# A change to a kernel

A Trainium2 kernel in Tile. Each change is traced through the code before it is run; then its result is given, and at the end why.

## The inputs

From the reference program:

~~~python
D_MODEL = 1024
BATCH = 1
SEQ = 1024
DEPTH = 2
GRID_W = 64
CTX_LEN = 256
BR_W = 512
D_A = BR_W
N_A = 64
H_A = D_A // N_A
R_DECAY = 64
R_ICLR = 64
GN_EPS = 64e-5
D_B = BR_W
CONV_K = 3
H_C = 4
DH_C = 64
DV_C = 2 * DH_C
D_QC = H_C * 2 * DH_C
D_C = H_C * DV_C
Q_BLOCK = 128
ROPE_BASE = 10000.0
N_BRANCH = 3
RMS_EPS = 1e-6
IN_WIDTHS = (D_A, D_A, D_A, R_DECAY, R_DECAY, R_ICLR, R_ICLR, D_A,
             D_B, D_B, D_B, D_B,
             D_QC, D_QC, D_C, D_C,
             N_BRANCH * D_MODEL)
N_IN = 4 * D_A + 2 * R_DECAY + 2 * R_ICLR + 4 * D_B + 2 * D_QC + 2 * D_C + N_BRANCH * D_MODEL
kernel_name = "hybrid_rwkv7_shortconv_diffattn_prefix_dit"
_drawn_inputs = setup_inputs
def setup_inputs(seed: int = 0) -> dict:
    key = jax.random.key(seed)
    ks = jax.random.split(key, 26)
    L, D = DEPTH, D_MODEL
    def nrm(k, shape, scale):
        return jax.random.normal(k, shape, jnp.float32) * scale
    return {
        "x": nrm(ks[0], (BATCH, SEQ, D), 1.0),
        "c": nrm(ks[1], (BATCH, D), 1.0),
        "ctx": nrm(ks[2], (BATCH, CTX_LEN, D), 1.0),
        "c_ctx": nrm(ks[3], (D,), 1.0),
        "w_mod": nrm(ks[4], (L, D, 3 * D), 0.5 * D ** -0.5),
        "b_mod": nrm(ks[5], (L, 3 * D), 0.02),
        "norm_g": 1.0 + nrm(ks[6], (L, D), 0.02),
        "w_in": nrm(ks[7], (L, D, N_IN), D ** -0.5),
        "decay_w0": jax.random.uniform(ks[8], (L, 2, D_A), jnp.float32, -5.0, 1.0),
        "decay_up": nrm(ks[9], (L, 2, R_DECAY, D_A), 0.1 * R_DECAY ** -0.5),
        "iclr_a0": nrm(ks[10], (L, 2, D_A), 0.5),
        "iclr_up": nrm(ks[11], (L, 2, R_ICLR, D_A), 0.1 * R_ICLR ** -0.5),
        "k_k": 0.85 + nrm(ks[12], (L, D_A), 0.05),
        "k_a": 1.0 + nrm(ks[13], (L, D_A), 0.05),
        "r_k": nrm(ks[14], (L, H_A, N_A), 0.1),
        "gn_g": 1.0 + nrm(ks[15], (L, D_A), 0.02),
        "gn_b": nrm(ks[16], (L, D_A), 0.02),
        "conv_w": nrm(ks[17], (L, CONV_K, D_B), CONV_K ** -0.5),
        "conv_b": nrm(ks[18], (L, D_B), 0.02),
        "qk_norm_g": 1.0 + nrm(ks[19], (L, 2, DH_C), 0.02),
        "lambda_qk": nrm(ks[20], (L, 4, DH_C), 0.1),
        "subln_g": 1.0 + nrm(ks[21], (L, DV_C), 0.02),
        "w_branch": nrm(ks[22], (L, N_BRANCH, BR_W, D), BR_W ** -0.5),
        "w_out": nrm(ks[23], (L, D, D), D ** -0.5),
    }
def setup_inputs(seed=0):
    import zlib
    import numpy as np
    out = dict(_drawn_inputs(seed))
    spreads = {}
    factors = {'norm_g': 4.55,
     'decay_up': 52.409,
     'iclr_up': 7.914,
     'k_k': 59.08,
     'k_a': 37.131,
     'gn_g': 64.0,
     'gn_b': 64.0,
     'conv_b': 43.564,
     'qk_norm_g': 26.201,
     'lambda_qk': 8.0,
     'subln_g': 64.0,
     'iclr_a0': 3.448}
    for name, (base, spread) in spreads.items():
        noise = np.random.default_rng([zlib.crc32(name.encode()), seed]).standard_normal(out[name].shape)
        drawn = base * np.exp(spread * noise) if base else spread * noise
        out[name] = __import__('jax').numpy.asarray(drawn.astype(out[name].dtype))
    for name, factor in factors.items():
        out[name] = (out[name] * factor).astype(out[name].dtype)
    return out
~~~

## The kernel

This version passes the check below. Parts that the changes do not touch are left out, as marked.

~~~python
import math
from contextlib import ExitStack
import concourse.bass as bass
import concourse.tile as tile
from concourse import mybir
from concourse._compat import with_exitstack
F32 = mybir.dt.float32
F32R = mybir.dt.float32r
I32 = mybir.dt.int32
AF = mybir.ActivationFunctionType
ALU = mybir.AluOpType
AX = mybir.AxisListType
PSUM = bass.MemoryType.PSUM
DRAM = bass.MemoryType.DRAM
NL = 2
T = 1280
TL = 1024
GROUPS = {True: [(0, 512), (512, 512), (1024, 256)], False: [(0, 512), (512, 512)]}
KAPPA = math.exp(-0.5)
FTH = 1
B_LW, B_KR, B_V, B_QD, B_KD, B_VD, B_UC, B_GZ, B_ZA, B_ZC, B_G = 0, 1, 5, 7, 9, 11, 13, 17, 21, 23, 25
V_W0, V_A0, V_KK, V_KA, V_RK, V_GG, V_GB, V_CW, V_CB, V_NG, V_BM, V_SG, NV = (
    0, 8, 16, 20, 24, 28, 32, 36, 48, 52, 60, 84, 85)
C_ID, C_BO, C_CM, C_MASK, C_ONE, C_SELB, C_SEL, C_E, C_J, NCONST = (
    0, 128, 256, 384, 512, 544, 672, 674, 930, 1058)
@with_exitstack
def tile_backbone(ctx: ExitStack, tc: tile.TileContext, xT_in, cond_in, w_mod, vecs, w_in, d_up, a_up,
                  qkg, lqk, w_br, w_out, consts, rope, out):
    nc = tc.nc
    te, ve, se, gp, dma = nc.tensor, nc.vector, nc.scalar, nc.gpsimd, nc.sync
    def pool(name, bufs=1, space=None, es=ctx):
        kw = {} if space is None else {"space": space}
        return es.enter_context(tc.tile_pool(name=name, bufs=bufs, **kw))
    const = pool("const")
    small = pool("small")
    big = pool("big")
    wp = pool("wp")
    dr = pool("dr", space=DRAM)
    pjs = [pool("pj", bufs=2, space=PSUM)]
    pjn = [0]
    def pj_tile():
        pjn[0] += 1
        return pjs[pjn[0] // 2 % len(pjs)].tile([128, 512], F32, tag="pj", name="pjt")
    cst = const.tile([128, NCONST], F32, name="cst")
    dma.dma_start(out=cst, in_=consts)
    ident = cst[:, C_ID:C_ID + 128]
    bones = cst[:, C_BO:C_BO + 128]
    cmat = cst[:, C_CM:C_CM + 128]
    mask = cst[:, C_MASK:C_MASK + 128]
    one32 = cst[:, C_ONE:C_ONE + 32]
    selb = cst[:, C_SELB:C_SELB + 128]
    jrev = cst[:, C_J:C_J + 128]
    sel2 = cst[:, C_SEL:C_SEL + 2]
    eye4 = cst[:, C_E:C_E + 256].rearrange("p (i m) -> p i m", m=8)
    eps = const.tile([128, 4], F32, name="eps")
    for i, v in enumerate((1e-6, 1e-12, 64e-5, 0.5)):
        ve.memset(eps[:, i:i + 1], v)
    rst = const.tile([128, 8, 64], F32, name="rst")
    ve.memset(rst, 1.0)
    ve.memset(rst[:, :, 0:1], 0.0)
    sc32 = const.tile([128, 8, 32], F32, name="sc32")
    ve.memset(sc32, 0.0)
    def dtile(shape, name):
        return dr.tile(shape, F32, name=name)
    x_dr = [xT_in] + [[dtile([128, T], f"x{l}_{k}") for k in range(8)] for l in range(1, NL)]
    kr_dr = [dtile([20, 128, 8, 128], f"kr{l}") for l in range(NL)]
    bk_dr = [dtile([20, 128, 8, 128], f"bk{l}") for l in range(NL)]
    v_dr = [[dtile([T, 512], f"v{l}_{d}") for d in range(2)] for l in range(NL)]
    bv_dr = [[dtile([128, T], f"bv{l}_{p}") for p in range(4)] for l in range(NL)]
    q_dr = [[dtile([128, T], f"q{l}_{h}") for h in range(4)] for l in range(NL)]
    k_dr = [[dtile([128, T], f"k{l}_{h}") for h in range(4)] for l in range(NL)]
# ... lines 72 to 77 left out
    o_dr = [[dtile([128, T], f"o{l}_{h}") for h in range(4)] for l in range(NL)]
    hTh = [None]
    hTl = [None]
    def big_pair(nm):
        hi = big.tile([128, 8, T], F32R, tag="bigh", name=nm + "h")
        lo = big.tile([128, 8, T], F32R, tag="bigl", name=nm + "l")
        return hi, lo
    def split(hi, lo, src):
        se.copy(out=hi, in_=src)
        ve.tensor_tensor(out=lo, in0=src, in1=hi, op=ALU.subtract)
    def wblock(src, nk=8):
        res = []
        for q in range(nk // 4):
            raw = wp.tile([128, 4, 256], F32, tag="wraw", name="wraw", bufs=2)
            dma.dma_start(out=raw, in_=src[:, 4 * q:4 * q + 4, :])
            hi = wp.tile([128, 4, 256], F32R, tag="whi", name="whi", bufs=3)
            lo = wp.tile([128, 4, 256], F32R, tag="wlo", name="wlo", bufs=3)
            split(hi, lo, raw)
            res.append((hi, lo))
        return res
    def mm3(ps, terms):
        n = 3 * len(terms)
        c = 0
        for (sh, sl), (mh, ml) in terms:
            for a, b in ((sh, mh), (sh, ml), (sl, mh)):
                te.matmul(out=ps, lhsT=a, rhs=b, start=(c == 0), stop=(c == n - 1))
                c += 1
    def cm_group(w, j, mov, t0, n):
        ps = pj_tile()
        terms = []
        for k in range(4 * len(w)):
            hi, lo = w[k // 4]
            s = slice(128 * j, 128 * j + 128)
            terms.append(((hi[:, k % 4, s], lo[:, k % 4, s]),
                          (mov[0][:, k, t0:t0 + n], mov[1][:, k, t0:t0 + n])))
        mm3(ps[:, :n], terms)
        return ps[:, :n]
    def cm_block(w, j, mov, groups, cb):
        for t0, n in groups:
            cb(cm_group(w, j, mov, t0, n), t0, n)
    def tm_block(w, pairs, cb):
        for i0 in pairs:
            ps = pj_tile().rearrange("p (e f) -> p e f", e=2)
            for e in range(2):
                t0 = (i0 + e) * 128
                terms = []
                for k in range(8):
                    hi, lo = w[k // 4]
                    terms.append(((hTh[0][:, k, t0:t0 + 128], hTl[0][:, k, t0:t0 + 128]),
                                  (hi[:, k % 4, :], lo[:, k % 4, :])))
                mm3(ps[:, e, :], terms)
            cb(ps, i0)
    def rsqrt_to(o, src, scale, ei, tmp):
        se.activation(out=tmp, in_=src, func=AF.Ln, scale=scale, bias=0.0 if ei is None else eps[:, ei:ei + 1])
        se.activation(out=o, in_=tmp, func=AF.Exp, scale=-0.5)
    def newton(rs, x, scale, tmp):
        ve.tensor_tensor(out=tmp, in0=rs, in1=rs, op=ALU.mult)
        ve.scalar_tensor_tensor(out=tmp, in0=x, scalar=-0.5 * scale, in1=tmp, op0=ALU.mult, op1=ALU.mult)
        ve.scalar_tensor_tensor(out=rs, in0=tmp, scalar=1.5, in1=rs, op0=ALU.add, op1=ALU.mult)
    def rsqrt_small(o, x, tmp):
        ve.tensor_scalar(out=tmp.bitcast(I32), in0=x.bitcast(I32), scalar1=1, scalar2=None, op0=ALU.logical_shift_right)
        ve.tensor_scalar(out=o.bitcast(I32), in0=tmp.bitcast(I32), scalar1=-1.0, scalar2=float(0x5f3759df),
                         op0=ALU.mult, op1=ALU.add)
        for _ in range(3):
            newton(o, x, 1.0, tmp)
    ones_t = const.tile([128, 128], F32, name="ones_t")
    ve.memset(ones_t, 1.0)
    cond = const.tile([128, 8, 2], F32, name="cond")
    cth = const.tile([128, 8, 2], F32, name="cth")
    dma.dma_start(out=cond, in_=cond_in)
    se.activation(out=cth, in_=cond, func=AF.Tanh, scale=0.5)
    ve.tensor_scalar(out=cth, in0=cth, scalar1=0.5, scalar2=0.5, op0=ALU.mult, op1=ALU.add)
    ve.tensor_tensor(out=sc32[:, :, 0:2], in0=cth, in1=cond, op=ALU.mult)
    vec, modT, G, up, hv = [], [], [], [], []
    for l in range(NL):
        vec.append(small.tile([128, NV], F32, name=f"vec{l}"))
        dma.dma_start(out=vec[l], in_=vecs[l])
        modT.append(small.tile([128, 24, 2], F32, name=f"modT{l}"))
        G.append(small.tile([128, 8, 2], F32, name=f"G{l}"))
        hv.append(small.tile([128, NV], F32, name=f"hv{l}"))
        ve.tensor_scalar(out=hv[l], in0=vec[l], scalar1=0.5, scalar2=None, op0=ALU.mult)
    def mod_stage(l, blocks):
        for b in blocks:
            ps = pj_tile()
            for q in range(2):
                raw = wp.tile([128, 4, 256], F32, tag="wraw", name="wraw", bufs=2)
                dma.dma_start(out=raw, in_=w_mod[l, b, :, 4 * q:4 * q + 4, :])
                for g in range(4):
                    te.matmul(out=ps[32 * g:32 * g + 32, 0:256], lhsT=sc32[:, 4 * q + g, :], rhs=raw[:, g, :],
                              start=(q == 0), stop=(q == 1), skip_group_check=True)
            mr = small.tile([128, 256], F32, tag="mr", name="mr", bufs=1)
            ve.tensor_copy(out=mr, in_=ps[:, 0:256])
            pm = pj_tile()
            for j in range(2):
                te.matmul(out=pm[:, 2 * j:2 * j + 2], lhsT=mr[:, 128 * j:128 * j + 128], rhs=sel2, start=True, stop=True)
            bm = vec[l][:, V_BM + 2 * b:V_BM + 2 * b + 2].unsqueeze(2).to_broadcast([128, 2, 2])
            m = modT[l][:, 2 * b:2 * b + 2, :]
            ve.tensor_tensor(out=m, in0=pm[:, 0:4].rearrange("p (j c) -> p j c", c=2), in1=bm, op=ALU.add)
            if 4 <= b < 8:
                ng = vec[l][:, V_NG + 2 * b - 8:V_NG + 2 * b - 6].unsqueeze(2).to_broadcast([128, 2, 2])
                ve.scalar_tensor_tensor(out=G[l][:, 2 * b - 8:2 * b - 6, :], in0=m, scalar=1.0, in1=ng, op0=ALU.add,
                                        op1=ALU.mult)
            elif b >= 8:
                ve.tensor_scalar(out=m, in0=m, scalar1=0.5, scalar2=None, op0=ALU.mult)
    def norm_stage(l, xt, xtok0, groups, sp, pps):
        for t0, n in groups:
            ci = 1 if t0 >= TL else 0
            ps = pps.tile([128, 512], F32, tag="st", name="st")
            for k in range(8):
                sq = sp.tile([128, 512], F32, tag="sq", name="sq", bufs=2)
                se.activation(out=sq[:, :n], in_=xt[k][:, t0:t0 + n], func=AF.Square)
                g = k % 4
                te.matmul(out=ps[32 * g:32 * g + 32, :n], lhsT=one32, rhs=sq[:, :n], start=(k < 4), stop=(k >= 4),
                          skip_group_check=True)
            st = sp.tile([128, 512], F32, tag="sts", name="sts", bufs=2)
            ve.tensor_copy(out=st[:, :n], in_=ps[:, :n])
            ps2 = pps.tile([128, 512], F32, tag="st", name="st")
            te.matmul(out=ps2[:, :n], lhsT=selb, rhs=st[:, :n], start=True, stop=True)
            rs = sp.tile([128, 512], F32, tag="rs", name="rs", bufs=2)
            ve.tensor_scalar(out=st[:, :n], in0=ps2[:, :n], scalar1=1.0 / 1024, scalar2=1e-6, op0=ALU.mult, op1=ALU.add)
            t = sp.tile([128, 512], F32, tag="ht", name="ht", bufs=3)
            rsqrt_to(rs[:, :n], st[:, :n], 1.0, None, t[:, :n])
            newton(rs[:, :n], st[:, :n], 1.0, t[:, :n])
            for k in range(8):
                t = sp.tile([128, 512], F32, tag="ht", name="ht", bufs=3)
                ve.scalar_tensor_tensor(out=t[:, :n], in0=xt[k][:, t0:t0 + n], scalar=G[l][:, k, ci:ci + 1],
                                        in1=rs[:, :n], op0=ALU.mult, op1=ALU.mult)
                sh = modT[l][:, k, ci:ci + 1]
                se.activation(out=hTh[0][:, k, t0:t0 + n], in_=t[:, :n], func=AF.Identity, bias=sh)
                ve.scalar_tensor_tensor(out=hTl[0][:, k, t0:t0 + n], in0=t[:, :n], scalar=sh,
                                        in1=hTh[0][:, k, t0:t0 + n], op0=ALU.add, op1=ALU.subtract)
    lam = [None]
    dd_all = [None]
    def proj_stage(l):
        full = l < NL - 1
        gall, gq = GROUPS[True], GROUPS[full]
        tall = list(range(0, 10, 2))
        tq = tall if full else list(range(0, 8, 2))
        hT = (hTh[0], hTl[0])
        es = ExitStack()
        p1 = pool("p1", es=es)
        ps = pool("p1s", bufs=2, space=PSUM, es=es)
        def t512(tag, bufs=2, n=512, dt=F32):
            return p1.tile([128, n], dt, tag=tag, name=tag, bufs=bufs)
        low = [[p1.tile([128, T], F32R, tag=f"low{i}{d}", name=f"low{i}{d}") for d in range(2)] for i in range(2)]
        w = wblock(w_in[l, B_LW])
        for i in range(2):
            def cb_low(p, t0, n):
                tl = t512("sq")
                se.activation(out=tl[:, :n], in_=p, func=AF.Copy if i else AF.Tanh)
                ll = t512("lol", dt=F32R, bufs=1)
                for d in range(2):
                    h = slice(64 * d, 64 * d + 64)
                    o = slice(64 - 64 * d, 128 - 64 * d)
                    se.copy(out=low[i][d][h, t0:t0 + n], in_=tl[h, :n])
                    ve.tensor_tensor(out=ll[h, :n], in0=tl[h, :n], in1=low[i][d][h, t0:t0 + n], op=ALU.subtract)
                    gp.dma_start(out=low[i][d][o, t0:t0 + n], in_=ll[h, :n])
            cm_block(w, i, hT, gall, cb_low)
        oka = p1.tile([128, 4], F32, tag="oka", name="oka")
        ve.tensor_scalar(out=oka, in0=hv[l][:, V_KA:V_KA + 4], scalar1=-1.0, scalar2=1.0, op0=ALU.mult, op1=ALU.add)
        def streams(pr, t0, n, uh, ul, ksb, kk, r):
            nc_ = n // 64
            for d in range(2):
                c0 = (1280 - t0 - n) // 64 if d else (0 if t0 >= TL else 4 + t0 // 64)
                rev = (lambda a: a[:, :n][:, ::-1]) if d else (lambda a: a[:, :n])
                c3 = lambda a: rev(a).rearrange("p (c t) -> p c t", t=64)
                f3 = lambda a: a[:, :n].rearrange("p (c t) -> p c t", t=64)
                tws = []
                for i, o in enumerate((V_W0, V_A0)):
                    pw = ps.tile([128, 512], F32, tag="pw", name="pw")
                    h = slice(64 * d, 64 * d + 64)
                    te.matmul(out=pw[:, :n], lhsT=uh[:, 2 * i + d, :], rhs=low[i][d][:, t0:t0 + n], start=True, stop=False)
                    te.matmul(out=pw[:, :n], lhsT=ul[h, 2 * i + d, :], rhs=low[i][d][h, t0:t0 + n], start=False, stop=True)
                    tw = t512(f"tw{i}", bufs=1)
                    c = o + 4 * d + pr
                    se.activation(out=tw[:, :n], in_=rev(pw), func=AF.Tanh, scale=0.5, bias=hv[l][:, c:c + 1])
                    tws.append(tw)
                tw, ta = tws
                se.activation(out=tw[:, :n], in_=tw[:, :n], func=AF.Identity, scale=0.5, bias=eps[:, 3:4])
                af = t512("af", bufs=1)
                se.activation(out=af[:, :n], in_=ta[:, :n], func=AF.Identity, scale=hv[l][:, V_KA + pr:V_KA + pr + 1],
                              bias=oka[:, pr:pr + 1])
                cs = t512("cs", bufs=1)
                ve.tensor_tensor_scan(out=cs[:, :n], data0=rst.rearrange("p c t -> p (c t)")[:, :n], data1=tw[:, :n],
                                      initial=0.0, op0=ALU.mult, op1=ALU.add)
                ce = p1.tile([128, 8, 65], F32, tag="ce", name="ce", bufs=1)
                gp.memset(ce[:, :, 0:1], 1.0)
                se.activation(out=ce[:, :nc_, 1:65], in_=f3(cs), func=AF.Exp, scale=-KAPPA)
                ic = t512("ic", bufs=1)
                se.activation(out=ic[:, :n], in_=cs[:, :n], func=AF.Exp, scale=KAPPA)
                gp.tensor_copy(out=dd_all[0][:, c0:c0 + nc_, 4 * d + pr], in_=ce[:, :nc_, 64])
                kr = p1.tile([128, 8, 2, 64], F32, tag="kr", name="kr", bufs=1)
                ve.scalar_tensor_tensor(out=kr[:, :nc_, 0, :], in0=c3(kk), scalar=-0.5, in1=ce[:, :nc_, 0:64],
                                        op0=ALU.mult, op1=ALU.mult)
                dst = kr_dr[l][c0:c0 + nc_, :, 4 * d + pr, :].rearrange("c p f -> p c f")
                if r is not None:
                    ve.tensor_tensor(out=kr[:, :nc_, 1, :], in0=c3(r), in1=ce[:, :nc_, 1:65], op=ALU.mult)
                    dma.dma_start(out=dst, in_=kr[:, :nc_].rearrange("p c s t -> p c (s t)"))
                else:
                    dma.dma_start(out=dst[:, :, 0:64], in_=kr[:, :nc_, 0, :])
                bk = p1.tile([128, 8, 2, 64], F32, tag="bkt", name="bkt", bufs=1)
# ... lines 279 to 288 left out
        for b in range(2):
            for pr in (2 * b, 2 * b + 1):
                w = wblock(w_in[l, B_KR + pr])
                uraw = p1.tile([128, 4, 128], F32, tag="uraw", name="uraw")
                for i, src in enumerate((d_up, a_up)):
                    for d in range(2):
                        for h in range(2):
                            dma.dma_start(out=uraw[64 * h:64 * h + 64, 2 * i + d, :],
                                          in_=src[l, 64 * d:64 * d + 64, 128 * pr:128 * pr + 128])
                uh = p1.tile([128, 4, 128], F32R, tag="uh", name="uh", bufs=1)
                ul = p1.tile([128, 4, 128], F32R, tag="ul", name="ul", bufs=1)
                split(uh, ul, uraw)
                bons[pr] = p1.tile([128, T], F32, tag="bon", name="bon", bufs=2)
                for t0, n in gall:
# ... lines 303 to 306 left out
                    sq = t512("sq")
                    se.activation(out=sq[:, :n], in_=p, func=AF.Square, scale=kkc)
                    pss = ps.tile([128, 512], F32, tag="st", name="st")
                    te.matmul(out=pss[:, :n], lhsT=bones, rhs=sq[:, :n], start=True, stop=True)
                    rs = t512("rs", bufs=1)
                    rsqrt_to(rs[:, :n], pss[:, :n], 1.0, 1, sq[:, :n])
                    kk = t512("kk")
                    ve.scalar_tensor_tensor(out=kk[:, :n], in0=ksb[:, :n], scalar=kkc, in1=rs[:, :n],
                                            op0=ALU.mult, op1=ALU.mult)
                    r = None
                    if full or t0 < TL:
                        p = cm_group(w, 1, hT, t0, n)
# ... lines 319 to 323 left out
                        pss = ps.tile([128, 512], F32, tag="st", name="st")
                        te.matmul(out=pss[:, :n], lhsT=bones, rhs=rk[:, :n], start=True, stop=True)
                        se.activation(out=bons[pr][:, t0:t0 + n], in_=pss[:, :n], func=AF.Copy, scale=0.5)
                    streams(pr, t0, n, uh, ul, ksb, kk, r)
            w = wblock(w_in[l, B_V + b])
            for j in range(2):
                pr = 2 * b + j
                def cb_v(p, t0, n):
# ... lines 332 to 337 left out
                    pt = ps.tile([128, 512], F32, tag="tr", name="tr")
                    for c in range(n // 128):
                        te.transpose(out=pt[:, 128 * c:128 * c + 128], in_=vcm[:, 128 * c:128 * c + 128], identity=ident)
                    src = pt
                    for d in range(2):
                        if d:
                            src = ps.tile([128, 512], F32, tag="tr", name="vrev")
                            te.matmul(out=src[:, :n], lhsT=jrev, rhs=vst[:, :n], start=True, stop=True)
                        vst = t512("vst")
                        se.copy(out=vst[:, :n], in_=src[:, :n])
                        for p_ in range(2):
                            dma.dma_start(out=v_dr[l][d][t0:t0 + n, 256 * p_ + 64 * pr:256 * p_ + 64 * pr + 64].rearrange(
# ... lines 350 to 358 left out
        gq_sb = p1.tile([128, 2, 2, 64], F32, tag="gq", name="gq")
        cs_t = p1.tile([128, 2, 10, 64], F32, tag="rope", name="ropet")
        tab = p1.tile([128, 2, 2, 10, 64], F32, tag="tab", name="tab")
# ... lines 362 to 367 left out
        for s, (blk, tl, dst) in enumerate(((B_QD, tq, q_dr[l]), (B_KD, tall, k_dr[l]))):
            for b in range(2):
                w = wblock(w_in[l, blk + b])
                def cb_qk(p, i0):
                    sq = t512("sq")
                    se.activation(out=sq, in_=p.rearrange("p e f -> p (e f)"), func=AF.Square)
                    ss = p1.tile([128, 8, 1], F32, tag="ss", name="ss", bufs=2)
                    ve.tensor_reduce(out=ss, in_=sq.rearrange("p (g d) -> p g d", d=64), axis=AX.X, op=ALU.add)
                    lr = p1.tile([128, 8, 1], F32, tag="lr", name="lr", bufs=2)
                    ve.tensor_scalar(out=ss, in0=ss, scalar1=1.0 / 64, scalar2=1e-6, op0=ALU.mult, op1=ALU.add)
                    rq = p1.tile([128, 8, 1], F32, tag="rq", name="rq", bufs=2)
# ... lines 379 to 393 left out
                    pt = ps.tile([128, 2, 2, 128], F32, tag="tr", name="tr")
# ... lines 395 to 398 left out
                    qt = p1.tile([128, 2, 256], F32, tag="qt", name="qt", bufs=2)
# ... lines 400 to 403 left out
        for b in range(2):
            w = wblock(w_in[l, B_VD + b])
            def cb_vd(p, i0):
                vt = p1.tile([128, 2, 256], F32, tag="qt", name="qt", bufs=2)
                se.copy(out=vt, in_=p)
                dma.dma_start(out=vd_dr[l][b][i0 * 128:i0 * 128 + 256, :].rearrange("(i p) f -> p i f", p=128),
                              in_=vt)
# ... lines 411 to 417 left out
        def off(t0):
            return t0 + 1 if t0 < TL else t0 + 3
        for pr in range(4):
            cu = p1.tile([128, T + 4], F32, tag="cu", name="cu", bufs=2)
            cv = p1.tile([128, T], F32, tag="cv", name="cv", bufs=2)
# ... lines 423 to 432 left out
            for t0, n in gq:
                o = off(t0)
                d = cv[:, t0:t0 + n]
                se.activation(out=d, in_=cu[:, o:o + n], func=AF.Identity, scale=cw[1], bias=cb)
                ve.scalar_tensor_tensor(out=d, in0=cu[:, o - 1:o - 1 + n], scalar=cw[0], in1=d, op0=ALU.mult, op1=ALU.add)
                ve.scalar_tensor_tensor(out=d, in0=cu[:, o + 1:o + 1 + n], scalar=cw[2], in1=d, op0=ALU.mult, op1=ALU.add)
            w = wblock(w_in[l, B_GZ + pr])
            for t0, n in gq:
# ... lines 441 to 443 left out
                th = t512("th")
                se.activation(out=th[:, :n], in_=p, func=AF.Tanh, scale=0.5)
                ve.scalar_tensor_tensor(out=th[:, :n], in0=th[:, :n], scalar=1.0, in1=p, op0=ALU.add, op1=ALU.mult)
                ve.tensor_tensor(out=d, in0=th[:, :n], in1=d, op=ALU.mult)
                dma.dma_start(out=y_dr[l][pr][:, t0:t0 + n], in_=d)
        es.close()
    def rwkv_stage(l):
# ... lines 451 to 457 left out
        def prep(c):
            y = full or c >= 4
            ny = 128 if y else 64
            kr = rp.tile([128, 8, 128], F32, tag="kr", name="kr", bufs=3)
            bkT = rp.tile([128, 8, 128], F32, tag="bkT", name="bkT", bufs=1)
            uv = rp.tile([128, 2, 2, 4, 64], F32, tag="uv", name="uv", bufs=2)
            dma.dma_start(out=bkT, in_=bk_dr[l][c])
            dma.dma_start(out=kr[:, :, 0:ny], in_=kr_dr[l][c, :, :, 0:ny])
            fw = 1024 + 64 * c if c < 4 else 64 * c - 256
            bw = 128 * ((1216 - 64 * c) // 128) + 64 * (c % 2)
            for d, row in enumerate((fw, bw)):
# ... lines 469 to 471 left out
            mb = rp.tile([128, 2, 2, 4, 128], F32, tag="mb", name="mb", bufs=3)
            mk = mask[:, 0:ny].unsqueeze(1).to_broadcast([128, 4, ny])
            for d in range(2):
                for p in range(2):
                    pa = pre.tile([128, 4, 128], F32, tag="pre", name="pa")
                    s = slice(64 * p, 64 * p + 64)
                    for pr in range(4):
                        te.matmul(out=pa[:, pr, 0:ny], lhsT=bkT[s, 4 * d + pr, :], rhs=kr[s, 4 * d + pr, 0:ny],
                                  start=True, stop=True)
                    ve.tensor_tensor(out=mb[:, d, p, :, 0:ny], in0=pa[:, :, 0:ny], in1=mk, op=ALU.mult)
            dg = rp.tile([128, 2, 4, 32], F32, tag="dg", name="dg", bufs=1)
# ... lines 483 to 486 left out
            bk = rp.tile([128, 2, 4, 128], F32, tag="bk", name="bk", bufs=2)
            for d in range(2):
                pt = pre.tile([128, 4, 128], F32, tag="pre", name="pt")
# ... lines 490 to 492 left out
            atf = rp.tile([128, 8, 132], F32, tag="at", name="at", bufs=1)
# ... lines 494 to 498 left out
            R = rp.tile([128, 32, 8], F32, tag="R", name="R", bufs=1)
            P = rp.tile([128, 4 * 7 * 28], F32, tag="P", name="P", bufs=1)
            t4 = rp.tile([128, 8, 4, 4], F32, tag="t4", name="t4", bufs=1)
# ... lines 502 to 504 left out
            def view(a, b, c):
                return P[:, 0:a * b * c].rearrange("p (a b c) -> p a b c", b=b, c=c)
            for i in (2, 1, 0):
                n = 4 - i
# ... lines 509 to 527 left out
            tt = rp.tile([128, 8, 32], F32, tag="tt", name="tt", bufs=3)
            ve.transpose(out=tt.rearrange("p u (m x) -> p m u x", x=4), in_=R.rearrange("p i m -> p m i"))
            return y, kr, mb, bk, uv, tt
        def chain(c, st, S, yst):
            y, kr, mb, bk, uv, tt = st
            half = [slice(64 * p, 64 * p + 64) for p in range(2)]
            X = chn.tile([128, 2, 4, 64], F32, tag="X", name="X")
            for d, pr, p in units:
                te.matmul(out=X[half[1 - p], d, pr, :], lhsT=mb[half[p], d, p, pr, 0:64], rhs=uv[half[p], d, p, pr, :],
                          start=(d == 0 and pr == 0), stop=False, skip_group_check=True)
            for d, pr, p in units:
                te.matmul(out=X[half[1 - p], d, pr, :], lhsT=kr[half[p], 4 * d + pr, 0:64], rhs=S[half[p], d, pr, :],
                          start=False, stop=False, skip_group_check=True)
            U = chn.tile([128, 2, 4, 64], F32, tag="U", name="U")
            for q in range(2):
                x1 = rp.tile([128, 2, 4, 64], F32, tag="xs", name="xs", bufs=2)
                se.copy(out=x1, in_=X)
                for d, pr, p in units:
                    b0 = 64 * (1 - p)
                    s = slice(b0 + 32 * q, b0 + 32 * q + 32)
                    te.matmul(out=U[s, d, pr, :], lhsT=tt[s, 4 * d + pr, :], rhs=x1[s, d, pr, :], start=True,
                              stop=True, skip_group_check=True)
                for p, cp in ((0, ve.tensor_copy), (1, se.copy)):
                    b0 = 64 * (1 - p)
                    s = slice(b0 + 32 * q, b0 + 32 * q + 32)
                    cp(out=uv[s, :, p], in_=U[s])
                if q == 0:
                    for d, pr, p in units:
                        b0 = 64 * (1 - p)
                        s = slice(b0, b0 + 32)
                        te.matmul(out=X[b0 + 32:b0 + 64, d, pr, :], lhsT=mb[s, d, p, pr, 32:64],
                                  rhs=uv[s, d, p, pr, :], start=False, stop=True, skip_group_check=True)
            D = chn.tile([128, 2, 4, 64], F32, tag="D", name="D")
            for d, pr, p in units:
                te.matmul(out=D[half[p], d, pr, :], lhsT=bk[:, d, pr, half[p]], rhs=uv[:, d, p, pr, :],
                          start=True, stop=True, skip_group_check=True)
            Sn = rp.tile([128, 2, 4, 64], F32, tag="S", name="S", bufs=2)
            ve.tensor_tensor(out=Sn, in0=D, in1=S, op=ALU.add)
            ve.tensor_tensor(out=f8(Sn), in0=f8(Sn), in1=dd_all[0][:, c, :].unsqueeze(2).to_broadcast([128, 8, 64]),
                             op=ALU.mult)
            if y:
                Y = chn.tile([128, 2, 4, 64], F32, tag="Y", name="Y")
                for d, pr, p in units:
                    te.matmul(out=Y[half[p], d, pr, :], lhsT=S[half[p], d, pr, :], rhs=kr[half[p], 4 * d + pr, 64:128],
                              start=(d == 0 and pr == 0), stop=False, skip_group_check=True)
                    te.matmul(out=Y[half[p], d, pr, :], lhsT=uv[:, d, p, pr, :], rhs=mb[:, d, p, pr, 64:128],
                              start=False, stop=True, skip_group_check=True)
                i = c % 2
                se.copy(out=yst[:, 0, :, 64 * i:64 * i + 64], in_=Y[:, 0])
                se.copy(out=yst[:, 1, :, 64 - 64 * i:128 - 64 * i][:, :, ::-1], in_=Y[:, 1])
                if i:
                    w = c // 2
                    for d, tb in enumerate((1024 + 128 * w if w < 2 else 128 * w - 256, 1152 - 128 * w)):
                        dma.dma_start(out=yd_dr[l][d][:, :, tb:tb + 128], in_=yst[:, d])
            return Sn
        S = rp.tile([128, 2, 4, 64], F32, tag="S", name="S", bufs=2)
        ve.memset(S, 0.0)
        sts = [prep(0), prep(1)]
        for c in range(20):
            if c % 2 == 0:
                yst = rp.tile([128, 2, 4, 128], F32, tag="yst", name="yst", bufs=1)
            S = chain(c, sts.pop(0), S, yst)
# ... lines 590 to 592 left out
    def z_stage(l, sp):
        gq = GROUPS[l < NL - 1]
        for blk, dst in ((B_ZA, za_dr[l]), (B_ZC, zc_dr[l])):
            for b in range(2):
                w = wblock(w_in[l, blk + b])
                for j in range(2):
                    def cb_z(p, t0, n):
                        th = sp.tile([128, 512], F32, tag="fth", name="fth", bufs=FTH)
                        se.activation(out=th[:, :n], in_=p, func=AF.Tanh, scale=0.5)
                        ve.scalar_tensor_tensor(out=th[:, :n], in0=th[:, :n], scalar=1.0, in1=p, op0=ALU.add,
                                                op1=ALU.mult)
                        dma.dma_start(out=dst[2 * b + j][:, t0:t0 + n], in_=th[:, :n])
                    cm_block(w, j, (hTh[0], hTl[0]), gq, cb_z)
    def g_stage(l, sp):
        gq = GROUPS[l < NL - 1]
        for i in range(3):
            for b in range(4):
                w = wblock(w_in[l, B_G + 4 * i + b])
                for j in range(2):
                    def cb_g(p, t0, n):
                        th = sp.tile([128, 512], F32, tag="fth", name="fth", bufs=FTH)
                        se.activation(out=th[:, :n], in_=p, func=AF.Tanh, scale=0.5)
                        dma.dma_start(out=th_dr[l][i][2 * b + j][:, t0:t0 + n], in_=th[:, :n])
                    cm_block(w, j, (hTh[0], hTl[0]), gq, cb_g)
    def attn_stage(l):
# ... lines 618 to 623 left out
        lq = ap.tile([128, 4, 64], F32, tag="lq", name="lq")
        lm = ap.tile([128, 4], F32, tag="lm", name="lm")
        dma.dma_start(out=lq, in_=lqk[l].partition_broadcast(128))
        for i in range(2):
            ve.tensor_tensor(out=lq[:, 2 * i], in0=lq[:, 2 * i], in1=lq[:, 2 * i + 1], op=ALU.mult)
            ve.tensor_reduce(out=lm[:, i:i + 1], in_=lq[:, 2 * i], axis=AX.X, op=ALU.add)
        se.activation(out=lm[:, 0:2], in_=lm[:, 0:2], func=AF.Exp)
        ve.tensor_tensor(out=lm[:, 2:3], in0=lm[:, 1:2], in1=lm[:, 0:1], op=ALU.subtract)
        ve.tensor_scalar(out=lm[:, 3:4], in0=lm[:, 2:3], scalar1=-lam_init, scalar2=None, op0=ALU.add)
        nlam = lm[:, 3:4]
        for h in range(4):
            kd = []
            for c in range(2):
                raw = ap.tile([128, T], F32, tag="araw", name="araw", bufs=1)
                for e in range(2):
                    dma.dma_start(out=raw[64 * e:64 * e + 64, :], in_=k_dr[l][h][64 * c:64 * c + 64, :])
                kh = ap.tile([128, T], F32R, tag=f"kh{c}", name="kh")
                kl = ap.tile([128, T], F32R, tag=f"kl{c}", name="kl")
                split(kh, kl, raw)
                kd.append((kh, kl))
            vh = ap.tile([128, 10, 128], F32R, tag="vh", name="vh")
            vl = ap.tile([128, 10, 128], F32R, tag="vl", name="vl")
            raw = ap.tile([128, 10, 128], F32, tag="araw", name="araw", bufs=1)
# ... lines 647 to 649 left out
            for qb in range(5 if full else 4):
                q0 = 256 * qb
                key0 = TL if q0 >= TL else 0
                nk = T - key0
                chunks = [(c, min(512, T - c)) for c in range(key0, T, 512)]
                nkt = nk // 128
                qraw = ap.tile([128, 2, 256], F32, tag="qraw", name="qraw", bufs=2)
# ... lines 657 to 659 left out
                qs = ap.tile([128, 2, 256], F32R, tag="qs", name="qs", bufs=2)
                se.copy(out=qs, in_=qraw)
                ve.tensor_tensor(out=qs[64:128], in0=qraw[64:128], in1=qs[64:128], op=ALU.subtract)
                ath = ap.tile([128, 10, 256], F32R, tag="ath", name="ath", bufs=1)
                atl = ap.tile([128, 10, 256], F32R, tag="atl", name="atl", bufs=1)
                for e in range(2):
                    ex, sm = [], []
                    for c in range(2):
                        mx = ap.tile([128, 4], F32, tag="mx", name="mx", bufs=4)
                        tiles = []
                        for x0, (c0, n) in enumerate(chunks):
                            s = pss.tile([128, 512], F32, tag="s", name="s")
# ... lines 672 to 677 left out
                        if nch > 1:
                            ve.tensor_reduce(out=mx[:, 0:1], in_=mx[:, 0:nch], axis=AX.X, op=ALU.max)
                        ve.tensor_scalar(out=mx[:, 3:4], in0=mx[:, 0:1], scalar1=-0.125, scalar2=None, op0=ALU.mult)
                        p = ap.tile([128, T], F32, tag=f"p{c}", name="p", bufs=2 - c)
                        sums = ap.tile([128, 4], F32, tag="sums", name="sums", bufs=4)
                        for x0, (c0, n) in enumerate(chunks):
                            o = c0 - key0
                            se.activation(out=p[:, o:o + n], in_=tiles[x0][:, :n], func=AF.Exp, scale=0.125,
                                          bias=mx[:, 3:4], accum_out=sums[:, x0:x0 + 1])
                        if nch > 1:
                            ve.tensor_reduce(out=sums[:, 0:1], in_=sums[:, 0:nch], axis=AX.X, op=ALU.add)
# ... lines 689 to 691 left out
                    ve.tensor_tensor(out=sm[1][:, 1:2], in0=sm[1][:, 1:2], in1=nlam, op=ALU.mult)
                    se.activation(out=ex[1][:, :nk], in_=ex[1][:, :nk], func=AF.Copy, scale=sm[1][:, 1:2])
                    ve.scalar_tensor_tensor(out=ex[0][:, :nk], in0=ex[0][:, :nk], scalar=sm[0][:, 1:2], in1=ex[1][:, :nk],
                                            op0=ALU.mult, op1=ALU.add)
                    for k0 in range(0, nkt, 4):
                        m = min(4, nkt - k0)
                        pt = pst.tile([128, 4, 128], F32, tag="at", name="at")
# ... lines 699 to 704 left out
                po = pst.tile([128, 256], F32, tag="at", name="o")
                mm3(po, [((vh[:, kt0 + k, :], vl[:, kt0 + k, :]), (ath[:, k, :], atl[:, k, :])) for k in range(nkt)])
                y = ap.tile([128, 256], F32, tag="oy", name="oy", bufs=2)
# ... lines 708 to 710 left out
    def load_set():
        se.preload_act_table_set("natural_log_exp_and_others")
    def branch_stage(l, mh, ml):
# ... lines 714 to 720 left out
        sgc = bp.tile([128, 1], F32, tag="sgc", name="sgc")
        ve.tensor_scalar(out=sgc, in0=hv[l][:, V_SG:V_SG + 1], scalar1=1.0 - lam_init, scalar2=None, op0=ALU.mult)
        def y_a(pr, t0, n):
            a, b, bv, za = (bp.tile([128, 512], F32, tag=t, name=t, bufs=2) for t in ("ra", "rb", "rbv", "rza"))
            for t, src in ((a, yd_dr[l][0][:, pr]), (b, yd_dr[l][1][:, pr]), (bv, bv_dr[l][pr]), (za, za_dr[l][pr])):
                dma.dma_start(out=t[:, :n], in_=src[:, t0:t0 + n])
            ve.tensor_tensor(out=a[:, :n], in0=a[:, :n], in1=b[:, :n], op=ALU.add)
            pc = pps.tile([128, 512], F32, tag="pc", name="pc")
            te.matmul(out=pc[:, :n], lhsT=cmat, rhs=a[:, :n], start=True, stop=True)
            se.activation(out=b[:, :n], in_=pc[:, :n], func=AF.Square)
            pv = pps.tile([128, 512], F32, tag="st", name="st")
            te.matmul(out=pv[:, :n], lhsT=bones, rhs=b[:, :n], start=True, stop=True)
            rsqrt_to(b[:, :n], pv[:, :n], 1.0 / 64, 2, a[:, :n])
            ve.scalar_tensor_tensor(out=a[:, :n], in0=pc[:, :n], scalar=hv[l][:, V_GG + pr:V_GG + pr + 1],
# ... lines 735 to 737 left out
            ve.tensor_tensor(out=a[:, :n], in0=a[:, :n], in1=za[:, :n], op=ALU.mult)
            return a
        def y_b(pr, t0, n):
            a = bp.tile([128, 512], F32, tag="ra", name="ra", bufs=2)
            dma.dma_start(out=a[:, :n], in_=y_dr[l][pr][:, t0:t0 + n])
            return a
        def y_c(h, t0, n):
            a, b, zc = (bp.tile([128, 512], F32, tag=t, name=t, bufs=2) for t in ("ra", "rb", "rza"))
            dma.dma_start(out=a[:, :n], in_=o_dr[l][h][:, t0:t0 + n])
            dma.dma_start(out=zc[:, :n], in_=zc_dr[l][h][:, t0:t0 + n])
            se.activation(out=b[:, :n], in_=a[:, :n], func=AF.Square)
            pv = pps.tile([128, 512], F32, tag="st", name="st")
            te.matmul(out=pv[:, :n], lhsT=ones_t, rhs=b[:, :n], start=True, stop=True)
            ln = bp.tile([128, 512], F32, tag="rbv", name="ln", bufs=2)
            rsqrt_to(b[:, :n], pv[:, :n], 1.0 / 128, 0, ln[:, :n])
            ve.scalar_tensor_tensor(out=a[:, :n], in0=a[:, :n], scalar=sgc, in1=b[:, :n], op0=ALU.mult, op1=ALU.mult)
            ve.tensor_tensor(out=a[:, :n], in0=a[:, :n], in1=zc[:, :n], op=ALU.mult)
            return a
        ysrc = (y_a, y_b, y_c)
        parts = [(0, 640), (640, 640)] if full else [(0, 512), (512, 512)]
        for p0, pn in parts:
            sub = [(c, pn // 2) for c in (0, pn // 2)] if full else [(0, pn)]
            acc = bp.tile([128, 8, 640], F32, tag="acc", name="acc", bufs=1)
            for n_, i in enumerate((1, 0, 2)):
                yh = bp.tile([128, 4, 640], F32R, tag="yh", name="yh", bufs=2)
                yl = bp.tile([128, 4, 640], F32R, tag="yl", name="yl", bufs=2)
# ... lines 764 to 766 left out
                for b in range(4):
                    w = wblock(w_br[l, i, b], nk=4)
                    for j in range(2):
                        db = 2 * b + j
                        th = bp.tile([128, 640], F32, tag="th", name="th", bufs=2)
                        dma.dma_start(out=th[:, :pn], in_=th_dr[l][i][db][:, p0:p0 + pn])
                        def cb(p, t0, n):
                            tn = th[:, t0:t0 + n]
                            if n_ == 0:
                                ve.scalar_tensor_tensor(out=acc[:, db, t0:t0 + n], in0=tn, scalar=1.0, in1=p,
                                                        op0=ALU.add, op1=ALU.mult)
                                return
                            ve.scalar_tensor_tensor(out=tn, in0=tn, scalar=1.0, in1=p, op0=ALU.add, op1=ALU.mult)
                            ve.tensor_tensor(out=acc[:, db, t0:t0 + n], in0=tn, in1=acc[:, db, t0:t0 + n], op=ALU.add)
                            if n_ == 2:
                                o = slice(p0 + t0, p0 + t0 + n)
                                split(mh[:, db, o], ml[:, db, o], acc[:, db, t0:t0 + n])
                        cm_block(w, j, (yh, yl), sub, cb)
        es.close()
    def out_stage(l, mh, ml, xn):
# ... lines 787 to 789 left out
        for b in range(4):
            w = wblock(w_out[l, b])
            for j in range(2):
                db = 2 * b + j
                xr = op.tile([128, T], F32, tag="xr", name="xr", bufs=2)
                nt = T if full else TL
                dma.dma_start(out=xr[:, :nt], in_=x_dr[l][db][:, :nt])
                def cb(p, t0, n):
                    ci = 1 if t0 >= TL else 0
                    g = modT[l][:, 16 + db, ci:ci + 1]
                    if full:
                        o = xn[:, db, t0:t0 + n]
                        ve.scalar_tensor_tensor(out=o, in0=p, scalar=g, in1=xr[:, t0:t0 + n], op0=ALU.mult, op1=ALU.add)
                        dma.dma_start(out=x_dr[l + 1][db][:, t0:t0 + n], in_=o)
                    else:
                        o = xr[:, t0:t0 + n]
                        ve.scalar_tensor_tensor(out=o, in0=p, scalar=g, in1=o, op0=ALU.mult, op1=ALU.add)
                        dma.dma_start(out=out[db, :, t0:t0 + n], in_=o)
# ... lines 808 to 812 left out
    xt = xp.tile([128, 8, T], F32, tag="x", name="x0")
# ... lines 814 to 816 left out
    hTh[0], hTl[0] = big_pair("hT0")
    norm_stage(0, [xt[:, k, :] for k in range(8)], 0, GROUPS[True], xp, pps)
    es0.close()
    for l in range(NL):
        lt = ExitStack()
        lp = pool(f"lp{l}", es=lt)
        dd_all[0] = lp.tile([128, 20, 8], F32, tag="dd", name="dd")
# ... lines 824 to 835 left out
        if l < NL - 1:
            es2 = ExitStack()
            xp = pool(f"xp{l + 1}", es=es2)
            xn = xp.tile([128, 8, T], F32, tag="x", name=f"x{l + 1}")
            out_stage(l, mh, ml, xn)
            pps = pool(f"np{l + 1}", bufs=2, space=PSUM, es=es2)
            hTh[0], hTl[0] = big_pair(f"hT{l + 1}")
            norm_stage(l + 1, [xn[:, k, :] for k in range(8)], 0, GROUPS[True], xp, pps)
            es2.close()
        else:
            out_stage(l, mh, ml, None)
_UNITS = ([12, 13] + [u for p in range(4) for u in (4 + p, p)] + list(range(8, 12)) + list(range(34, 46))
          + [u for p in range(4) for u in (26 + p, 22 + p)] + [u for p in range(4) for u in (18 + p, 30 + p)]
          + list(range(14, 18)) + list(range(46, 74)))
def _layout(inputs):
# ... lines 851 to 871 left out
    c[r, C_J + 127 - r] = 1
    bo = (r[:, None] // 64 == r[None, :] // 64).astype(f)
    c[:, C_BO:C_BO + 128] = bo
    c[:, C_CM:C_CM + 128] = np.eye(128, dtype=f) - bo / 64
    t = np.arange(64)
    c[:, C_MASK:C_MASK + 64] = (r[:, None] % 64 < t[None, :])
    c[:, C_MASK + 64:C_MASK + 128] = (r[:, None] % 64 <= t[None, :])
    c[:, C_ONE:C_ONE + 32] = 1
    c[::32, C_SELB:C_SELB + 128] = 1
    c[::32, C_SEL] = 1
    c[1::32, C_SEL + 1] = 1
    e = (np.arange(32)[None, :, None] == 4 * np.arange(8)[None, None, :] + (r % 4)[:, None, None])
    c[:, C_E:C_E + 256] = e.reshape(128, 256)
    a["consts"] = c
    rows = TL // 64
    row = np.repeat(np.arange(rows), 64).astype(f)
    col = np.tile(np.arange(64), rows).astype(f)
    inv = (f(10000.0) ** (-np.arange(16, dtype=f) / f(16))).astype(f)
    ang = np.concatenate([row[:, None] * inv, col[:, None] * inv], axis=-1).reshape(TL, 2, 1, 16)
    cos = np.ones((T, 2, 2, 16), f)
    sin = np.zeros((T, 2, 2, 16), f)
# ... lines 893 to 896 left out
    a["rope"] = tabs.transpose(2, 0, 1, 3)
    return {k: np.ascontiguousarray(v) for k, v in a.items()}
_INS = ["xT", "cond", "w_mod", "vecs", "w_in", "d_up", "a_up", "qkg", "lqk", "w_br", "w_out", "consts", "rope"]
def kernel(**inputs):
# ... lines 901 to 908 left out
    for name in _INS:
        a = laid[name]
        arrays[f"in_{name}_dram"] = a
        args.append(nc.dram_tensor(f"in_{name}_dram", a.shape, _mybir.dt.from_np(a.dtype), kind="ExternalInput").ap())
    args.append(nc.dram_tensor("out_0_dram", (8, 128, TL), F32, kind="ExternalOutput").ap())
# ... lines 914 to 916 left out
    o = _np.asarray(r.results[0]["out_0_dram"])
    return _np.ascontiguousarray(o.reshape(1024, TL).T).reshape(1, TL, 1024)
~~~

## The check

Each version is built for the chip and then run in the instruction-level simulator with its race detector on. The run must end, and the outputs must be finite and agree with the reference within bounds. A version can fail by a data race, a semaphore race, a deadlock, NaN or inf, wrong values, a read of memory that it has not written, or a refusal by the build. The simulator fills memory that was never written with NaN and refuses most reads of bytes that still belong to an earlier tile. Tile gives a tile its slot at its first write; tiles of one tag take their slots in the order in which the code first writes them, while other ready work may be reordered; a deadlock over slots is found when the kernel is built.

## Change 1, to the kernel above

~~~diff
--- before.py
+++ after.py
@@ -18,6 +18,7 @@
 GROUPS = {True: [(0, 512), (512, 512), (1024, 256)], False: [(0, 512), (512, 512)]}
 KAPPA = math.exp(-0.5)
 FTH = 1
+LS = True
 B_LW, B_KR, B_V, B_QD, B_KD, B_VD, B_UC, B_GZ, B_ZA, B_ZC, B_G = 0, 1, 5, 7, 9, 11, 13, 17, 21, 23, 25
 V_W0, V_A0, V_KK, V_KA, V_RK, V_GG, V_GB, V_CW, V_CB, V_NG, V_BM, V_SG, NV = (
     0, 8, 16, 20, 24, 28, 32, 36, 48, 52, 60, 84, 85)
@@ -128,6 +129,12 @@
                 mm3(ps[:, e, :], terms)
             cb(ps, i0)
     def rsqrt_to(o, src, scale, ei, tmp):
+        if LS:
+            with tc.tile_critical():
+                se.preload_act_table_set("natural_log_exp_and_others")
+                se.activation(out=tmp, in_=src, func=AF.Ln, scale=scale, bias=0.0 if ei is None else eps[:, ei:ei + 1])
+            se.activation(out=o, in_=tmp, func=AF.Exp, scale=-0.5)
+            return
         se.activation(out=tmp, in_=src, func=AF.Ln, scale=scale, bias=0.0 if ei is None else eps[:, ei:ei + 1])
         se.activation(out=o, in_=tmp, func=AF.Exp, scale=-0.5)
     def newton(rs, x, scale, tmp):
~~~

### Trace

1. The diff has two hunks. Hunk one adds a module constant `LS = True`. Hunk two gives `rsqrt_to` a branch: inside `tc.tile_critical()` it issues `se.preload_act_table_set("natural_log_exp_and_others")` and then the Ln activation, and outside the block the Exp activation, then returns. No tile, tag, pool, shape or index is added. The buffers touched are those of the callers: `o`, `src`, `tmp` and the `eps` column.

2. The name `LS` is read only inside `rsqrt_to`, is assigned at module level before any call, and no printed line assigns another `LS`. The old two activations become unreachable. The arithmetic is letter for letter the same: Ln with `scale`, `bias=0.0 if ei is None else eps[:, ei:ei + 1]`, then Exp with `scale=-0.5`.

3. Is the added call legal? The same method with the same string stands in `load_set()`, on the same `se`. No printed line calls `load_set()`. The call takes no memory operand, so it cannot race on SBUF or PSUM. Lowering inside a critical block rests on the builder.

4. Could a table choice yield wrong values? The Trainium skill's page on activation LUTs lists the set `natural_log_exp_and_others` as holding both exp and ln. The Ln follows the load directly on one engine, so its set is active. The Exp is outside, so a Tanh may be scheduled between the two. That page says a compiler pass puts a load before every activation that needs one, so a set switch in between costs time and leaves the value correct.

5. The callers, first trip. `norm_stage`, t0=0, n=512: `st` is written by `ve.tensor_scalar`, and `t` of tag "ht" (bufs=3) is new, so its first write falls inside the critical block. Then Exp writes `rs`, new in "rs" (bufs=2), outside the block.

6. Can the first write of "ht" inside an atomic block wait for ever? Within one group, nine "ht" tiles are written: one for the rsqrt and eight in the k loop. On group 0 the first takes slot 0. On group 1 (t0=512) the rsqrt tile is the tenth and needs the slot of the seventh, the loop tile k=5. That one's readers are `se.activation(out=hTh[0]...` and the `ve.scalar_tensor_tensor` to `hTl`; both come earlier in the code and depend on nothing in the block. Group 2 (n=256) is alike, with the nineteenth tile waiting on the sixteenth. The block holds only two scalar instructions and none of them releases that slot, so no cycle closes.

7. `proj_stage`: `rsqrt_to(rs[:, :n], pss[:, :n], 1.0, 1, sq[:, :n])`. `sq` was written by Square and read by the `bones` matmul into `pss`. The Ln overwrites `sq`, after that matmul, and reads `pss`, written by it. Both orders reach the block from outside. The block reads one PSUM bank on ScalarE; its producer TensorE precedes it by the data dependency. `rs` (bufs=1) is first written by Exp outside, and waits on the previous trip's `kk` product, which is earlier work.

8. `y_a`: `tmp` is `a`, read by the `cmat` matmul before; `pv` is in "st". `b` is read by the `bones` matmul and then rewritten by Exp. `y_c`: `ln` of tag "rbv" (bufs=2) is first written in the block; earlier holders in that tag are `bv` tiles and `ln` tiles of previous trips, whose readers come earlier. Again nothing inside the block is needed to free them. Part of `y_a` is left out, but no line of it is altered.

9. Does the critical block drop a wait? It is described as atomic for scheduling, and accesses in it are still made through tiles. Between preload and Ln there is no data to hand over. Exp reads `tmp` right behind the Ln, and the Trainium skill's VectorE page warns that same-engine read-after-write can be stale without a semaphore, naming a ScalarE accumulator case. Here the Exp lies outside the block, where Tile generates the wait, and the Ln is a tracked access to `tmp`. Had Exp sat inside, the hand-over would be in doubt; it does not.

10. The neighbours on the queue: the block pins two instructions together on ScalarE only. A ready Copy or Tanh waits behind them or goes ahead, and each keeps its own dependencies. `newton` after `norm_stage`'s call rewrites the same `t` and reads `rs`; it depends on Exp by ordinary tracking.

11. Weighing: no size, value or index alters, and the slot waits end at earlier work. The riskiest new access is the first write of `t` ("ht") or `ln` ("rbv") inside the critical block. It is closed by `se.activation(out=o, in_=tmp, func=AF.Exp, scale=-0.5)` standing outside, and by every earlier holder's readers coming earlier in the code. What remains open is the builder's handling of slots in a critical block, a possible deadlock at build. The forecast is a pass.

Verdict before the run: it passes the check (chance of passing: 72 in 100).

### Result

The version passed the check.

## Why change 1 passed

A near version failed with a data race:

~~~text
RaceCondition: Single-core race (core 0)
READ(ht_436) without proper synchronization with prior op WRITE(ht_436) which is Activation instruction #12, but this READ is only synchronized with Activation instructions through #11.
Prior Instruction I-440 : ACT Activation out=[dt.float32@ht_436_set:[[512, 128], [1, 512]]] in=[dt.float32@sts_430_set:[[512, 128], [1, 512]], 0, 1, 0] func=ActivationFunctionType.Ln 
Current Instruction I-441 : ACT Activation out=[dt.float32@rs_434_set:[[512, 128], [1, 512]]] in=[dt.float32@ht_436_set:[[512, 128], [1, 512]], 0, -0.5, 0] func=ActivationFunctionType.Exp 
~~~

From that version to this one:

~~~diff
--- before.py
+++ after.py
@@ -134,5 +134,5 @@
                 se.preload_act_table_set("natural_log_exp_and_others")
                 se.activation(out=tmp, in_=src, func=AF.Ln, scale=scale, bias=0.0 if ei is None else eps[:, ei:ei + 1])
-                se.activation(out=o, in_=tmp, func=AF.Exp, scale=-0.5)
+            se.activation(out=o, in_=tmp, func=AF.Exp, scale=-0.5)
             return
         se.activation(out=tmp, in_=src, func=AF.Ln, scale=scale, bias=0.0 if ei is None else eps[:, ei:ei + 1])
~~~

The place most easily broken is the hand-over of `tmp` from Ln to Exp on ScalarE. In this version only the preload and the Ln stand in `with tc.tile_critical():`, and `se.activation(out=o, in_=tmp, func=AF.Exp, scale=-0.5)` stands after it, so the Exp's read of `tmp` is a dependency across the block's edge, which Tile covers with a wait.

The near version kept that Exp inside the block. Its message names the pair: I-440, the Ln that writes `ht_436`, and I-441, the Exp that reads it, "only synchronized with Activation instructions through #11" while the Ln is #12. The `[1, 512]` operands named ht, sts and rs match the call in `norm_stage` with n = 512. Moving one line out is the whole difference, so that the block got no semaphore between its own instructions follows from the two runs; the language description offers critical sections for custom synchronization.

The rule that one engine's program order does not cover a read after a write comes from the message for ScalarE. The Trainium skill's VectorE page measures it on trn2 for consecutive VectorE instructions and for a ScalarE accumulator output used as the next `scale`; a plain ScalarE tensor hand-over is not measured there. The preload hands no data to the Ln, so the remaining block needs no inner wait.

The trace in hindsight. The forecast was right. Step 9 decided it: it asked whether the block drops a wait, and saw that Exp "lies outside the block, where Tile generates the wait"; its remark that an Exp inside would be in doubt is what the near version shows. The slot counts of steps 5 and 6 hold: nine "ht" tiles per group, the tenth waiting on the seventh (k=5), the nineteenth on the sixteenth. Step 6's "depend on nothing in the block" is too broad as worded, and holds only for the waiting group's block: those readers use `t`, made from `rs`, which the Exp fills from the earlier group's Ln; they need nothing of the waiting group's block. The result settles the doubt over slots first written in a critical block, for this build. Step 8 met left-out lines, part of `y_a`.

To carry over. When instructions are put into a `tile_critical()` block, check each write whose reader is in the same block, even on one engine: keep the reader outside, or order it inside with a semaphore wait or an explicit drain.
